# A change to a kernel

A Trainium2 kernel in raw Bass. Each change is traced through the code before it is run; then its result is given, and at the end why.

## The inputs

From the reference program:

~~~python
D_MODEL = 1024
BATCH = 1
SEQ = 1024
DEPTH = 1
N_META = 16
GRID_W = 64
HEAD_DIM = 64
N_Q_HEADS = 8
N_KV_HEADS = 2
GQA_GROUP = N_Q_HEADS // N_KV_HEADS
ATTN_WIDTH = N_Q_HEADS * HEAD_DIM
KV_WIDTH = N_KV_HEADS * HEAD_DIM
FOURIER_GROUPS = 8
FOURIER_GROUP_DIM = 64
FOURIER_WIDTH = FOURIER_GROUPS * FOURIER_GROUP_DIM
MIX_WIDTH = FOURIER_WIDTH + ATTN_WIDTH
IN_WIDTH = 2 * FOURIER_WIDTH + ATTN_WIDTH + 2 * KV_WIDTH + ATTN_WIDTH
SPLIT_POINTS = (FOURIER_WIDTH, 2 * FOURIER_WIDTH, 2 * FOURIER_WIDTH + ATTN_WIDTH,
                2 * FOURIER_WIDTH + ATTN_WIDTH + KV_WIDTH,
                2 * FOURIER_WIDTH + ATTN_WIDTH + 2 * KV_WIDTH)
Q_BLOCK = 128
ROPE_THETA = 10000.0
AXIS_ROT_DIM = HEAD_DIM // 2
AXIS_N_FREQ = AXIS_ROT_DIM // 2
EPS = 1e-6
ATT_HEADS = 8
ATT_WIDTH = ATT_HEADS * HEAD_DIM
CONV_GROUPS = 8
CONV_WIDTH = D_MODEL - ATT_WIDTH
CONV_K = 3
FFN_CONV_K = 3
D_FF = 2816
RMS_EPS = 1e-6
_drawn_inputs = setup_inputs
def setup_inputs(seed=0):
    out = dict(first_inputs(seed))
    for name, value in second_inputs(seed + 1).items():
        if name != "x":
            out[name + "_2"] = value
    return out
def setup_inputs(seed=0):
    import zlib
    import numpy as np
    out = dict(_drawn_inputs(seed))
    spreads = {}
    factors = {'b_fmix': 4.271, 'q_norm_g': 8.0, 'k_norm_g': 8.0}
    for name, (base, spread) in spreads.items():
        noise = np.random.default_rng([zlib.crc32(name.encode()), seed]).standard_normal(out[name].shape)
        drawn = base * np.exp(spread * noise) if base else spread * noise
        out[name] = __import__('jax').numpy.asarray(drawn.astype(out[name].dtype))
    for name, factor in factors.items():
        out[name] = (out[name] * factor).astype(out[name].dtype)
    return out
~~~

## The kernel

This version passes the check below. Parts that the changes do not touch are left out, as marked.

~~~python
from contextlib import ExitStack
import concourse.bass as bass
import numpy as np
from concourse import mybir
F32 = mybir.dt.float32
F32R = mybir.dt.float32r
ALU = mybir.AluOpType
ACT = mybir.ActivationFunctionType
AX = mybir.AxisListType.X
P = 128
D = 1024
KT = D // P
# ... lines 13 to 21 left out
FW = 512
# ... lines 23 to 59 left out
UNIT = 2 * KT * 3
HALF_UNIT = UNIT // 2
COVER = 20
AHEAD = 3 * UNIT + COVER
LAST = 20
# ... lines 65 to 98 left out
def spread(total, parts):
    return [total * (i + 1) // parts - total * i // parts for i in range(parts)]
def stick_tile(i):
    h, t = divmod(i, TT)
# ... lines 103 to 113 left out
def apportion(total, weights):
    bounds = [round(total * sum(weights[:i]) / sum(weights)) for i in range(len(weights) + 1)]
# ... lines 116 to 119 left out
def mix_slices():
    out = [[0, 0, 0] for _ in range(STEPS + 2)]
    for s, size in enumerate(SEGMENTS):
        first = 2 * TT * s - 1 if s else 0
        end = 2 * TT * (s + 1) - 2 if s < 3 else STEPS + 2
        total = UNIT * size - COVER + (HALF_UNIT if s < 3 else -LAST)
        for i, m in zip(range(first, end), apportion(total, [beside_share(i) for i in range(first, end)])):
# ... lines 127 to 185 left out
HT = FT // 2
STEPS_DOWN = 7 * HT
D1, D5, D6, D2, D7, D3, D4 = range(7)
F_BLOCKS = (((0, 0),), ((1, 0), (1, 1)), ((0, 0),), ((0, 1),), ((1, 1),), ((0, 1),), ((1, 1),))
W_BLOCKS = (((0, 0),), ((0, 1),), ((1, 1),), ((1, 0),), ((1, 1), (0, 1)), ((1, 1),), ())
F_SUM_TURN = {D5: 0, D6: 1, D7: 2, D3: 3}
W_SUM_TURN = {D5: 0, D6: 1, D2: 2, D7: 3}
def landed(q, blocks):
    return 16 + 16 * sum(len(blocks[x // HT]) for x in range(q % 4, q + 1, 4))
def f_summed(q):
    return SUMS + HT * F_SUM_TURN[q // HT] + q % HT + 1
def w_summed(q, n):
    return WEIGHT_SUMS + HT * W_SUM_TURN[n] + q % HT + 1
# ... lines 199 to 204 left out
def w_low(q):
    if q < 4:
        return "up_lo", OPERANDS + q + 1
    if q < HT:
        return "up_lo", OPERANDS + 6 + 2 * (q - 4)
    return "dn_w_lo", q - HT + 1
# ... lines 211 to 227 left out
up_in0 up_in1 up_sum up_hi up_lo up_used up_copy up_whole up_bank t_sum t_hi t_lo
dn_mm dn_sq dn_w_lo up_c up_s up_g up_f f_out f_stored
""".split()
def two_block_kernel(nc, a, const, scratch, out):
    ctx = ExitStack()
    with ctx:
        S = {name: ctx.enter_context(nc.semaphore(name)) for name in SEMS}
        TM = tm_signals()
# ... lines 236 to 360 left out
        FSUMS = at("ffn_mid_sums", [P, HT, FW], R1 + 8192)
        GL = at("last_gain", [P, D], R1 + 13824)
        JUNK3 = at("junk3", [P, FW], R1 + 14848)
        WT2 = at("w_down_sums", [P, HT, FW], R1 + 16384)
# ... lines 365 to 367 left out
        WRL = at("w_down_raw", [P, 4, 2 * FW], R2 + 17408)
# ... lines 369 to 411 left out
        def f_source(eng, q):
            n, i = divmod(q, HT)
            if n in F_SUM_TURN:
                eng.wait_ge(S["t_sum"], f_summed(q))
                return down_raw(q)[:, 0:FW] if n == D7 else FSUMS[:, i, :]
            eng.wait_ge(S[f"rows_in{q % 4}"], landed(q, F_BLOCKS))
            return down_raw(q)[:, 0:FW]
        def w_source(eng, q):
            n, i = divmod(q, HT)
            if n in (D5, D6, D7, D4):
                eng.wait_ge(S["up_sum"], w_summed(q, D2 if n == D4 else n))
            else:
                eng.wait_ge(S[f"rows_in{4 + q % 4}"], landed(q, W_BLOCKS))
            return WRL[:, q % 4, 0:FW] if n in (D2, D7, D3) else WT2[:, i, :]
# ... lines 426 to 470 left out
                r = DH * (g % 2)
                sp.dma_start(WBD[r:r + DH, g // 2, r:r + DH], a["w_fmix"][0, g]).then_inc(S["cw_in"], 16)
        @block.sync
        def _(sp):
            sp.dma_start(IDENT[:, :], const["ident"]).then_inc(S["consts"], 16)
            sp.dma_start(GROW[:, :], a["norm_g"][0, :].rearrange("(k p) -> k p", p=P)).then_inc(S["consts"], 16)
            sp.dma_start(XALL[:, 1, :], x_tile(1)).then_inc(S["rows_in1"], 16)
            up = a["w_up_2"][0].rearrange("(k p) n -> p k n", p=P)
            for n, c in enumerate(ORDER):
                if c == 2:
                    small_loads(sp)
                if c == C_BR:
                    sp.wait_ge(S["vh_set"], HEADS)
                    sp.wait_ge(S["vh_hi"], HEADS)
                    for b in range(2):
                        sp.wait_ge(S[f"at_st{b}"], 16 * (PAIRS // 4 * 3 // 2))
                    for f in range(3):
                        sp.dma_start(ATR[:, f, :], scratch["att"][P * f:P * f + P, :]).then_inc(S["as_in"], 16)
                if c == C_BR + 1:
                    sp.wait_ge(S["z_mm"], STEPS)
                    sp.wait_ge(S["cv_st"], 64)
                    for f in range(4):
                        sp.dma_start(CTR[:, f, :], scratch["conv"][P * f:P * f + P, :]).then_inc(S["ct_in"], 16)
                if n >= 2:
                    sp.wait_ge(S["w_split"], n - 1)
                if c >= C_UP:
                    sp.dma_start(WS[:, n % 2, 0:WCH].rearrange("p (k n) -> p k n", k=KT),
                                 up[:, :, (c - C_UP) * FF:(c - C_UP) * FF + P]).then_inc(S[f"w_staged{n % 2}"], 16)
                    continue
                width, parts = w_dram[c]
                for first, src in parts if c else ():
                    size = int(np.prod(src.shape[1:]))
                    dst = WS[:, n % 2, first:first + size]
                    if len(src.shape) == 3:
                        dst = dst.rearrange("p (k n) -> p k n", k=src.shape[1])
                    sp.dma_start(dst, src).then_inc(S[f"w_staged{n % 2}"], 16)
                if c < 2:
                    for t in ((3,), (5, 7))[c]:
                        sp.dma_start(XALL[:, t, :], x_tile(t)).then_inc(S[f"rows_in{t}"], 16)
            for c in range(C_UP + 2, C_UP + 4):
                f, g = divmod(c - C_UP, 2)
                sp.wait_ge(S["w_split"], c - 1)
                sp.dma_start(WS[:, c % 2, 0:WCH].rearrange("p (k n) -> p k n", k=KT),
                             up[:, :, P * f + FF * g:P * f + FF * g + P]).then_inc(S[f"w_staged{c % 2}"], 16)
            def load_pair(m):
                if m == 0:
                    sp.wait_ge(S["w_split"], C_UP + 4)
                elif m == 1:
                    sp.wait_ge(S["w_used"], C_UP + 2)
                else:
                    sp.wait_ge(S["up_lo"], 7 * (m - 1))
                for g in range(2):
                    first = FF * g + P * (CLASSIC + m)
                    dst = RAW2[:, g, :] if m % 2 else WS[:, g, 0:WCH]
                    sp.dma_start(dst.rearrange("p (k n) -> p k n", k=KT), up[:, :, first:first + P])\
                        .then_inc(S[f"up_in{m % 2}"], 16)
            def store_mid(f):
                sp.wait_ge(S["up_f"], f + 2)
                sp.dma_start(scratch["ffn_mid"][P * f:P * f + P, :], FFS[:, f % 2, :]).then_inc(S[f"spill{f % 2}"], 16)
            down = a["w_down_2"][0]
            def load_f(q):
                n, i = divmod(q, HT)
                if q < 2:
                    sp.wait_ge(S["up_lo"], 7 * (FAST - 1))
                elif q < 4:
                    sp.wait_ge(S["up_used"], fast_done(FAST - 1, S3))
                else:
                    sem, value = f_low(q - 4)
                    sp.wait_ge(S[sem], value)
                for x, (h, g) in enumerate(F_BLOCKS[n]):
                    j = i + HT * g
                    sp.wait_ge(S[f"spill{j % 2}"], GATES_OUT + 16 * (j // 2 + 1))
                    sp.dma_start(down_raw(q)[:, FW * x:FW * x + FW], scratch["ffn_mid"][P * j:P * j + P, FW * h:FW * h + FW])\
                        .then_inc(S[f"rows_in{q % 4}"], 16)
            def load_w(q):
                n, i = divmod(q, HT)
                if q < HT:
                    sp.wait_ge(S["up_used"], fast_done(FAST - 1, S1 if q < 8 else S2))
                if q == HT:
                    sp.wait_ge(S["up_lo"], OPERANDS)
# ... lines 551 to 556 stand in the diff
                    sp.dma_start(dst, down[P * j:P * j + P, FW * h:FW * h + FW]).then_inc(S[f"rows_in{4 + q % 4}"], 16)
            load_pair(0)
            load_pair(1)
            store_mid(0)
            load_pair(2)
            store_mid(1)
            for m in range(3, FAST):
                load_pair(m)
                store_mid(m - 1)
            load_f(0)
            load_f(1)
            store_mid(FT - 3)
            for q in range(4):
                load_w(q)
            store_mid(FT - 2)
            load_f(2)
            load_f(3)
            for q in range(4, 8):
                load_f(q)
                load_w(q)
            store_mid(FT - 1)
            for q in range(8, STEPS_DOWN):
                load_f(q)
                load_w(q)
        @block.gpsimd
        def _(pool):
            def split(c, s, hi, lo, width, staged, free, used="w_used"):
                pool.wait_ge(S[f"w_staged{s}"], staged)
                if free is not None:
                    pool.wait_ge(S[used], free)
                w = width - 8
                pool.tensor_tensor(hi[:, w:width], WS[:, s, w:width], ZERO[:, :], ALU.add)
                pool.tensor_scalar(hi[:, 0:w], WS[:, s, 0:w], 1.0, 0.0, ALU.mult, ALU.add).then_inc(S["w_hi"], 1)
                pool.wait_ge(S["w_hi"], c + 1)
                pool.tensor_tensor(lo[:, 0:width], WS[:, s, 0:width], plain(hi[:, 0:width]),
                                   ALU.subtract).then_inc(S["w_split"], 1)
            pool.memset(ONE[:, 1:2], 1.0).then_inc(S["zero_set"], 1)
            pool.memset(ZERO[:, :], 0.0).then_inc(S["zero_set"], 1)
            pool.wait_ge(S["zero_set"], 2)
            peeled = C_KV + 4
            staged = [0, 0]
            for c in range(peeled):
                staged[c % 2] += 16 * len(w_dram[c][1])
                if c == C_FIN:
                    pool.wait_ge(S["v_chain"], REFINE * 3)
                elif c == C_DFT:
                    pool.wait_ge(S["fold_sum"], 2)
                elif c == C_DFT + 2:
                    pool.wait_ge(S["fold_sum"], 8)
                split(c, c % 2, *slot(c), w_dram[c][0], staged[c % 2], c - 3 if c >= 4 else None)
            pool.wait_ge(S["tm_free"], T_KV)
            pool.memset(plain(VV[:, TT, :, :]), 0.0).then_inc(S["vv_set"], 1)
            pool.memset(plain(VV[:, 0:TT, :, DH:2 * DH]), 1.0).then_inc(S["vv_set"], 1)
            pool.wait_ge(S["vv_set"], 2)
            pool.memset(plain(VV[0:META, TT, :, DH:2 * DH]), 1.0).then_inc(S["vv_set"], 1)
            pool.memset(plain(VV[META_LO:META_LO + META, TT, :, DH:2 * DH]), 1.0).then_inc(S["vv_set"], 1)
            pool.wait_ge(S["vv_set"], 4)
            def run(c_from, c_to, parts):
                whole = (c_to - c_from) // 4 * 4
                if whole:
                    with pool.Fori(0, whole // 4) as i:
                        for k in range(4):
                            c = c_from + k
                            split(i * 4 + c, c % 2, *slot(c), WCH,
                                  i * (32 * parts) + (staged[c % 2] + 16 * parts * (k // 2 + 1)), i * 4 + (c - 3))
                    for x in range(2):
                        staged[x] += 8 * parts * whole
                for c in range(c_from + whole, c_to):
                    staged[c % 2] += 16 * parts
                    split(c, c % 2, *slot(c), WCH, staged[c % 2], c - 3)
            run(peeled, C_OUT + 3, 1)
            pool.wait_ge(S["w_split"], C_OUT + 3)
            def gated(p):
                row, _, buf = pair_place(p)
                b = p // 2
                pool.wait_ge(S["o_bank"], p + 1)
                pool.wait_ge(S[f"gate_in{b % 2}"], 16 * (b // 2 + 1))
                pool.tensor_tensor(OT[row, buf, :], OT[row, buf, :], AG[row, b % 2, PAIR * (p % 2):PAIR * (p % 2) + PAIR],
                                   ALU.mult).then_inc(S["o_out"], 1)
            def gated_lo(p):
                row, col, buf = pair_place(p)
                pool.wait_ge(S["o_hi"], p + 1)
                pool.tensor_tensor(MIXA[row, 1, p // 8, col], OT[row, buf, :], plain(MIXA[row, 0, p // 8, col]),
                                   ALU.subtract).then_inc(S["o_lo"], 1)
            pool.wait_ge(S["pr_t"], KTILES + TT)
            pool.memset(plain(PTM[:, :]), 0.0).then_inc(S["pt_zero"], 1)
            pool.wait_ge(S["pt_zero"], 1)
            for i in range(STEPS):
                t = slice(P * (i % 4), P * (i % 4) + P)
                pool.wait_ge(S["pt_hi"], 3 * i + 3)
                if i >= 7:
                    pool.wait_ge(S["o_out"], (i - 7) // 2 + 1)
                if i >= 10:
                    pool.wait_ge(S["o_lo"], (i - 10) // 2 + 1)
                pool.tensor_scalar(PTM[META_VLO:META_VLO + META, t], plain(PTM[0:META, t]), 1.0, 0.0,
                                   ALU.mult, ALU.add).then_inc(S["pt_meta"], 1)
                pool.wait_ge(S["pt_meta"], i + 1)
                if i == 1:
                    run(C_OUT + 3, C_OUT + 4, 1)
                    pool.wait_ge(S["w_split"], C_OUT + 4)
                if i >= 6 and i % 2 == 0:
                    gated((i - 6) // 2)
                if i >= 9 and i % 2:
                    gated_lo((i - 9) // 2)
            gated(PAIRS - 3)
            gated_lo(PAIRS - 4)
            gated(PAIRS - 2)
            gated_lo(PAIRS - 3)
            gated(PAIRS - 1)
            gated_lo(PAIRS - 2)
            gated_lo(PAIRS - 1)
            run(C_OUT + 4, C_BR, 1)
            run(C_BR, C_OUT2, 2)
            for n in range(C_OUT2, C_UP + 4):
                c = ORDER[n] if n < len(ORDER) else n
                staged[n % 2] += 16
                if c == C_UP + 2:
                    pool.wait_ge(S["nt_xn"], N_A4 + TT)
                if c in (C_UP, C_UP + 1):
                    split(n, n % 2, SIDE[:, c - C_UP, 0, :], SIDE[:, c - C_UP, 1, :], WCH, staged[n % 2], C_OUT2)
                else:
                    split(n, n % 2, *slot(c), WCH, staged[n % 2], c - 3)
            def weight_sums(m):
                if m:
                    pool.wait_ge(S["up_lo"], 7 * m)
                else:
                    pool.wait_ge(S["w_used"], C_UP + 2)
                pool.wait_ge(S[f"up_in{m % 2}"], 32 * (m // 2 + 1))
                a11, a12, a21, a22 = (raw_operand(m, o) for o in (A11, A12, S1, A22))
                s2, s3, s4 = (raw_operand(m, o) for o in (S2, S3, S4))
                pool.tensor_tensor(s3, a11, a21, ALU.subtract).then_inc(S["up_sum"], 1)
                pool.wait_ge(S["up_sum"], 4 * m + 1)
                pool.tensor_tensor(a21, a21, a22, ALU.add).then_inc(S["up_sum"], 1)
                pool.wait_ge(S["up_sum"], 4 * m + 2)
                pool.tensor_tensor(s2, a21, a11, ALU.subtract).then_inc(S["up_sum"], 1)
                pool.wait_ge(S["up_sum"], 4 * m + 3)
                pool.tensor_tensor(s4, a12, s2, ALU.subtract).then_inc(S["up_sum"], 1)
            def operand_lo(m, o):
                hi, lo = fast_slot(o)
                pool.wait_ge(S["up_hi"], fast_done(m, o))
                pool.tensor_tensor(lo, raw_operand(m, o), plain(hi), ALU.subtract).then_inc(S["up_lo"], 1)
            for m in range(FAST):
                weight_sums(m)
                for o in range(7):
                    operand_lo(m, o)
            def down_f_lo(q):
                pool.wait_ge(S["t_hi"], SUMS + q + 1)
                pool.tensor_tensor(FS[:, q % 4, 1, :], f_source(pool, q), plain(FS[:, q % 4, 0, :]),
                                   ALU.subtract).then_inc(S["up_lo"], 1)
            def down_w_lo(q):
                hi, lo = fast_slot(q % 8)
                pool.wait_ge(S["up_hi"], OPERANDS + q + 1)
# ... lines 709 to 717 stand in the diff
            def settle(nt=0, tm=0, fm=0):
                for name, count in (("nt_free", 2 * nt), ("tm_free", tm), ("fm_free", fm)):
                    if count:
                        pe.wait_ge(S[name], count)
            def three(dst, sh, sl, mh, ml, first, last, skip_group_check=False):
                pe.matmul(dst, sh, mh, start=first, stop=False, skip_group_check=skip_group_check)
                pe.matmul(dst, sh, ml, start=False, stop=False, skip_group_check=skip_group_check)
                return pe.matmul(dst, sl, mh, start=False, stop=last, skip_group_check=skip_group_check)
            def transpose_tile(n, n0, first_use, rows=P):
                pe.wait_ge(S["nt_xn"], n + 1)
                if n - first_use >= 2:
                    pe.wait_ge(S["nt_free"], 2 * (n - 1))
                for h in range(2):
                    for k in range(4 * h, 4 * h + 4):
                        ins = pe.transpose(pair_tiles(n % 2)[:, k, 0:rows], XN[first_use][0:rows, n % 2, P * k:P * k + P],
                                           IDENT[0:rows, 0:rows])
                    ins.then_inc(S["nt_mm"], 1)
            def tm_units(t0, units, c0, chunks, ncols, stat, before=None, after=None, follows=False, lead=1,
                         paired=True):
                def part(u, j):
                    n, ins = t0 + u, None
                    if j == 0:
                        if before is not None:
                            before(u)
                        if u >= 4 or follows:
                            pe.wait_ge(S["tm_free"], n - 3)
                    if u == 0:
                        pe.wait_ge(S["w_split"], turn_of(c0 + j) + 1)
                    mh, ml = slot(c0 + j)
                    for q in range(WCH // ncols):
                        k = j * (WCH // ncols) + q
                        sh, sl = stat(u, k)
                        ins = three(PB[0:sh.shape[1], tm_bank(n), 0:ncols], sh, sl, mh[:, q * ncols:(q + 1) * ncols],
                                    ml[:, q * ncols:(q + 1) * ncols], k == 0, k == KT - 1)
                    if u == units - 1:
                        ins.then_inc(S["w_used"], 1)
                    elif j == chunks - 1:
                        ins.then_inc(S["tm_mm"], 1)
                for j in range(chunks):
                    for u in range(lead):
                        part(u, j)
                if after is not None:
                    for u in range(lead):
                        after(u)
                for u in range(lead, units - 2 if paired else units):
                    for j in range(chunks):
                        part(u, j)
                    if after is not None:
                        after(u)
                if not paired:
                    return
                for j in range(chunks):
                    part(units - 2, j)
                    part(units - 1, j)
                if after is not None:
                    after(units - 2)
                    after(units - 1)
            def fm_unit(c, mov, banks, between=None, halves=range(2)):
                pe.wait_ge(S["w_split"], c + 1)
                sh, sl = slot(c)
                for h in halves:
                    for k in range(KT):
                        mh, ml = mov(k, h)
                        ins = three(PB[:, 2 * banks + h, :], sh[:, P * k:P * k + P], sl[:, P * k:P * k + P],
                                    mh, ml, k == 0, k == KT - 1)
                        if h == 1 and k == KT - 1:
                            ins.then_inc(S["w_used"], 1)
                        elif c == C_AGATE + 3 and k == KT - 1:
                            ins.then_inc(S["gate3_half"], 1)
                        if between is not None:
                            between(KT * h + k)
            pe.wait_ge(S["consts"], 32)
            def first_tile(t):
                transpose_tile(N_A1 + FIRST_TILES.index(t), N_A1, N_A1, tokens_of(t)[1])
            def fin_unit(n):
                f, c = FIN[n]
                if c == 0:
                    pe.wait_ge(S["w_split"], C_FIN + f + 1)
                if f == 0 and c:
                    pe.wait_ge(S["nt_free"], 2 * (2 * c + 3))
# ... lines 798 to 947 left out
            def scores(i, parts=range(3)):
                h, t = divmod(i, TT)
# ... lines 950 to 1031 left out
            def mix(count):
                nonlocal at_unit, at_matmul
                for _ in range(count):
                    h, m = divmod(at_matmul, UNIT // 2)
                    k, x = divmod(m, 3)
                    if at_matmul == 0:
                        pe.wait_ge(S["w_split"], C_MIX + at_unit + 1)
                    if m == 0 and at_unit:
                        sem, value = mix_free(at_unit - 1, h)
                        pe.wait_ge(S[sem], value)
# ... lines 1042 to 1201 left out
            def down_tile(q, t):
                n, i = divmod(q, HT)
                bank = (0 if n in (D5, D2, D3) else 4) + t
                if i == 0:
# ... lines 1206 to 1209 left out
                    elif n in (D6, D2):
                        pe.wait_ge(S["up_copy"], PARTS + 4 * (n == D2) + t + 1)
                    else:
                        pe.wait_ge(S["up_whole"], PARTS + {D7: 0, D3: 4, D4: 8}[n] + t + 1)
                sh, sl = (FS[:, q % 4, x, P * t:P * t + P] for x in range(2))
                start = n in (D1, D5, D2, D3)
                return three(PB[:, bank, :], sh, sl, *fast_slot(q % 8), start and i == 0, i == HT - 1,
                             skip_group_check=not start)
            def down_operands(q):
                for sem, value in (f_low(q), w_low(q)):
                    pe.wait_ge(S[sem], value)
            for q in range(STEPS_DOWN - 4):
# ... lines 1222 to 1225 left out
            for t in range(4):
                for q in range(STEPS_DOWN - 4, STEPS_DOWN):
# ... lines 1228 to 1232 left out
                    elif q == STEPS_DOWN - 1:
                        ins.then_inc(S["dn_mm"], 1)
        @block.scalar
        def _(act):
# ... lines 1237 to 1261 left out
            def ready(n):
                name, value = TM[n]
                act.wait_ge(S[name], value)
            for t in (0, TT, 2, 4, 6):
                act.dma_start(XALL[0:tokens_of(t)[1], t, :], x_tile(t)).then_inc(S[f"rows_in{t}"], 16)
# ... lines 1267 to 1273 left out
            def first_square(t):
                rows = tokens_of(t)[1]
                act.wait_ge(S[f"rows_in{t}"], 16)
# ... lines 1277 to 1449 left out
            def load_a_gate(b):
                h, c = divmod(b, 2)
# ... lines 1452 to 1523 left out
            def load_residual(m):
                c, u = divmod(m, TT)
# ... lines 1526 to 1649 left out
            def split_hi(raw, hi, f, loaded, value, done):
                act.wait_ge(S[loaded], value)
                act.activation(hi[:, f, :], raw[:, f, :], ACT.Copy).then_inc(S[done], 1)
# ... lines 1653 to 1712 left out
            def mix_out(m):
                c, u = divmod(m, TT)
# ... lines 1715 to 1758 left out
            def operand_hi(m, o):
# ... lines 1760 to 1763 left out
                if o in SUM_TURN:
                    act.wait_ge(S["up_sum"], 4 * m + SUM_TURN[o])
# ... lines 1766 to 1846 left out
            for q in range(6, STEPS_DOWN):
# ... lines 1848 to 1852 left out
                if q in (HT * (D2 + 1) + 6, HT * (D7 + 1) + 6, HT * (D3 + 1) + 5):
                    n = q // HT - 1
                    turn = {D2: 1, D7: 2, D3: 3}[n]
                    for t in range(4):
                        act.wait_ge(S["up_whole"], PARTS + 4 * turn + t + 1)
                        source, col = {D2: (Y2[:, t, 0:FW], 8 + t), D7: (Y2[:, 4 + t, FW:D], 12 + t),
# ... lines 1859 to 1864 left out
            for t in range(4):
                if t < 3:
                    act.wait_ge(S["dn_mm"], t + 1)
                else:
                    act.wait_ge(S["w_used"], C_DOWN + STEPS_DOWN)
# ... lines 1870 to 1879 left out
        def _(v):
# ... lines 1881 to 1896 left out
            def ready(n):
                name, value = TM[n]
                v.wait_ge(S[name], value)
# ... lines 1900 to 2158 left out
            def residual(m):
                c, u = divmod(m, TT)
# ... lines 2161 to 2293 left out
                v.wait_ge(S["as_hi"], f + 1)
                v.tensor_tensor(ATC[1][:, f, :], ATR[:, f, :], plain(ATC[0][:, f, :]), ALU.subtract).then_inc(S["as_done"], 1)
            for f in range(KT):
                v.wait_ge(S["gl_sig"], f + 1)
                v.wait_ge(S["br_mm"], f + 1)
                v.tensor_tensor(MT[:, 1, :], pair(branch_pair(f, 0)), GLD[:, f % 2, 1, :], ALU.mult).then_inc(S["mg_free"], 1)
                v.wait_ge(S["w_used"], C_BR + f + 1)
                if f:
                    v.wait_ge(S["mr_done"], f)
                v.tensor_tensor(MT[:, 0, :], pair(branch_pair(f, 1)), GLD[:, f % 2, 0, :], ALU.mult).then_inc(S["mg_free"], 1)
                v.wait_ge(S["mg_free"], 2 * f + 2)
                v.tensor_tensor(MT[:, 0, :], MT[:, 0, :], MT[:, 1, :], ALU.add).then_inc(S["mg_t"], 1)
                v.wait_ge(S["mr_hi"], f + 1)
                v.tensor_tensor(MR[:, 1, f, :], MT[:, 0, :], plain(MR[:, 0, f, :]), ALU.subtract).then_inc(S["mr_done"], 1)
            v.wait_ge(S["gains_in"], 64)
            for s in range(TT + LAG):
                if s >= LAG:
                    lo_of_tile(N_A4 + s - LAG, A4, P * (s - LAG))
                refine_pair(s)
                if s < TT:
                    link(v.scalar_tensor_tensor(out=Y[:, s, :], in0=Y[:, s, :], scalar=RX[:, s:s + 1], in1=GP[:, :],
                                                op0=ALU.mult, op1=ALU.mult))
                    v.wait_ge(S[f"res_in{s % 2}"], X1_IN + 16 * (s // 2 + 1))
                    v.tensor_tensor(Y[:, s, :], Y[:, s, :], XRR[:, s % 2, :], ALU.add).then_inc(S["x2_out"], 1)
                if 1 <= s <= TT:
                    t = s - 1
                    normalise(N_A4, t, Y[:, t, :], RX[:, 8 + t:9 + t])
            v.sem_inc(S["up_f"], 1)
            def quarter(k, h, x):
                return plain(A4[:, x, 4 * k:4 * k + 4, FW * h:FW * h + FW])
            def summed(op, x):
                return TRAW[:, op, x, :, :]
            def difference(op, of, less):
                mark(v.tensor_tensor(summed(op, 1), quarter(*of, 0), quarter(*less, 0), ALU.subtract))
                link(v.tensor_tensor(summed(op, 0), quarter(*of, 1), quarter(*less, 1), ALU.subtract))
                v.tensor_tensor(summed(op, 1), summed(op, 1), summed(op, 0), ALU.add).then_inc(S["t_sum"], 1)
            def less_sum(op, of, less, after):
                v.wait_ge(S["t_sum"], after)
                link(v.tensor_tensor(summed(op, 1), quarter(*of, 0), summed(less, 1), ALU.subtract))
                v.tensor_tensor(summed(op, 1), summed(op, 1), quarter(*of, 1), ALU.add).then_inc(S["t_sum"], 1)
            def less_parts(op, of, less):
                mark(v.tensor_tensor(summed(op, 1), quarter(*of, 0), plain(TSUM[:, less, 0, :, :]), ALU.subtract))
                link(v.tensor_tensor(summed(op, 0), quarter(*of, 1), plain(TSUM[:, less, 1, :, :]), ALU.subtract))
                v.tensor_tensor(summed(op, 1), summed(op, 1), summed(op, 0), ALU.add).then_inc(S["t_sum"], 1)
            def sum_lo(n, op):
                v.wait_ge(S["t_hi"], n + 1)
                v.tensor_tensor(TSUM[:, op, 1, :, :], summed(op, 1), plain(TSUM[:, op, 0, :, :]), ALU.subtract).then_inc(S["t_lo"], 1)
            def taps(f, g, source, done):
                w1, w0 = (VEC[:, x, f + FT * g:f + FT * g + 1] for x in (1, 0))
                n = 2 * f + g + 1
                v.wait_ge(S["up_c"], n)
                v.scalar_tensor_tensor(out=UB[:, g, 1:N_TOK], in0=source[:, 0:N_TOK - 1], scalar=w1,
                                       in1=UB[:, g, 1:N_TOK], op0=ALU.mult, op1=ALU.add).then_inc(S["up_s"], 1)
                v.wait_ge(S["up_s"], n)
                v.scalar_tensor_tensor(out=UB[:, g, 2:N_TOK], in0=source[:, 0:N_TOK - 2], scalar=w0,
                                       in1=UB[:, g, 2:N_TOK], op0=ALU.mult, op1=ALU.add).then_inc(S[done], 1)
            def classic_taps(f, g):
                taps(f, g, pair((2 * f + g + 2) % 4), "fm_free")
            def gated_mid(f):
                v.wait_ge(S["up_g"], f + 1)
                if f >= 2:
                    v.wait_ge(S[f"spill{f % 2}"], GATES_OUT + 16 * (f // 2))
                v.tensor_tensor(FFS[:, f % 2, :], UB[:, 0, :], UB[:, 1, :], ALU.mult).then_inc(S["up_f"], 1)
            def whole(m, to, i, sem, value):
                bank = PB[:, quadrants(m)[to], :]
                v.wait_ge(S[sem], value)
                v.tensor_tensor(bank, bank, part_copy(m, i), ALU.add).then_inc(S["up_whole"], 1)
            def down_f_sum(q):
                n, i = divmod(q, HT)
                raw, total = down_raw(q), FSUMS[:, i, :]
                v.wait_ge(S[f"rows_in{q % 4}"], landed(q, F_BLOCKS))
                if n == D5:
                    ins = v.tensor_tensor(total, raw[:, 0:FW], raw[:, FW:2 * FW], ALU.add)
                elif n == D6:
                    sem, value = f_low(q - HT)
                    v.wait_ge(S[sem], value)
                    ins = v.tensor_tensor(total, total, raw[:, 0:FW], ALU.subtract)
                elif n == D7:
                    ins = v.tensor_tensor(raw[:, 0:FW], raw[:, 0:FW], total, ALU.subtract)
                else:
# ... lines 2374 to 2390 stand in the diff
                                ALU.subtract).then_inc(S["t_lo"], 1)
            def down_w_lo(q):
                hi, lo = fast_slot(q % 8)
                v.wait_ge(S["up_hi"], OPERANDS + q + 1)
                v.tensor_tensor(lo, w_source(v, q), plain(hi), ALU.subtract).then_inc(S["dn_w_lo"], 1)
            v.wait_ge(S["x2_stored"], 16 * TT)
            v.wait_ge(S["nt_free"], 2 * (N_A4 + TT))
            difference(0, (0, 1), (0, 0))
            less_sum(1, (1, 1), 0, 1)
            sum_lo(0, 0)
            sum_lo(1, 1)
            classic_taps(0, 0)
            classic_taps(0, 1)
            difference(2, (1, 1), (0, 1))
            gated_mid(0)
            sum_lo(2, 2)
            less_parts(3, (1, 0), 1)
            sum_lo(3, 3)
            classic_taps(1, 0)
            classic_taps(1, 1)
            for m in range(FAST):
                v.wait_ge(S["up_copy"], 4 * m + 1)
                whole(m, (0, 0), 0, "up_used", fast_done(m, A12))
                gated_mid(CLASSIC + m - 1)
                whole(m, (1, 1), 1, "up_copy", 4 * m + 4)
                if m == FAST - 1:
                    down_f_lo(0)
                    down_f_lo(1)
                whole(m, (0, 1), 2, "up_used", fast_done(m, S4))
                if m == FAST - 1:
                    down_f_lo(2)
                    down_f_lo(3)
                whole(m, (1, 0), 3, "up_used", fast_done(m, A22))
                v.wait_ge(S["up_whole"], 4 * m + 4)
                for g in range(2):
                    taps(CLASSIC + m, g, fast_tile(m, g), "up_bank")
            gated_mid(FT - 1)
            def collect(n, t):
                turn = {D6: 0, D2: 1, D7: 2, D3: 3}[n]
                left, right = Y2[:, t, 0:FW], Y2[:, t, FW:D]
                below = Y2[:, 4 + t, FW:D]
                v.wait_ge(S["w_used"], C_DOWN + HT * (n + 1))
                if n == D6:
                    v.wait_ge(S["up_copy"], PARTS + 4 + t + 1)
                    ins = v.tensor_tensor(right, PB[:, 4 + t, :], below, ALU.add)
                elif n == D2:
                    ins = v.tensor_tensor(left, PB[:, t, :], left, ALU.add)
                elif n == D7:
                    v.wait_ge(S["up_whole"], PARTS + t + 1)
                    ins = v.tensor_tensor(below, PB[:, 4 + t, :], below, ALU.add)
                else:
                    ins = v.tensor_tensor(right, PB[:, t, :], right, ALU.add)
                ins.then_inc(S["up_whole"], 1)
            def weigh(m, cols, n):
                v.wait_ge(S["dn_sq"], n)
                mark(v.tensor_tensor(Y2[:, m, cols], Y2[:, m, cols], GL[:, cols], ALU.mult))
            def squares_of(m, count):
                v.tensor_tensor(SS[:, m:m + count], SS[:, m:m + count], SS[:, 8 + m:8 + m + count],
                                ALU.add).then_inc(S["rs_ss"], 1)
            def last(m, cols):
                v.wait_ge(S[f"res_in{m % 2}"], X2_IN + 32 * (m // 4 + 1))
                v.scalar_tensor_tensor(out=Y2[:, m, cols], in0=Y2[:, m, cols], scalar=RSTD[:, m:m + 1],
                                       in1=XF[:, m % 4, cols], op0=ALU.mult, op1=ALU.add).then_inc(S["f_out"], 1)
            lower, upper, every = slice(0, FW), slice(FW, D), slice(0, D)
            v.wait_ge(S["gains_in"], 80)
            for q in range(HT - 1, STEPS_DOWN):
# ... lines 2457 to 2464 stand in the diff
                for n in (D6, D2, D7, D3):
                    if q == HT * (n + 1) + 3:
                        for t in range(4):
                            collect(n, t)
                for t in range(4):
                    if q == HT * (D7 + 1) + 4 + t:
                        weigh(t, lower, t + 1)
                    if q == HT * (D7 + 1) + 8 + t:
                        weigh(4 + t, upper, 4 + t + 1)
                if q == HT * (D3 + 1) + 6:
                    v.wait_ge(S["dn_sq"], 12)
                    squares_of(0, 4)
                if q == HT * (D3 + 1) + 7:
                    for t in range(4):
                        weigh(t, upper, 12)
                if q == HT * (D3 + 1) + 8:
                    refine(P, 0, 4, 1.0 / D, RSTD)
                    v.wait_ge(S["v_chain"], chain[0])
                    last(0, every)
            for m in range(1, 4):
                last(m, every)
            for t in range(4):
                m = 4 + t
                v.wait_ge(S["dn_sq"], 12 + t + 1)
                squares_of(m, 1)
                mark(v.tensor_tensor(Y2[:, m, lower], PB[:, 4 + t, :], GL[:, lower], ALU.mult))
                refine(P, m, 1, 1.0 / D, RSTD)
                v.wait_ge(S["v_chain"], chain[0])
                for cols in (lower, upper) if t == 3 else (every,):
                    last(m, cols)
def weight_chunks(a, const):
    def token_major(w, first, n, order=None):
        per = WCH // n
        v = w.rearrange("(k p) n -> p k n", p=P)
        return [(WCH, [(0, v[:, per * j:per * j + per, first:first + n])]) for j in order or range(KT // per)]
    def feature_tile(w, first):
        return (WCH, [(0, w.rearrange("(k p) n -> p k n", p=P)[:, :, first:first + P])])
    w1, w2 = a["w_in"][0], a["w_in_2"][0]
    out = [feature_tile(w1, P * f) for f in range(4)]
    out += [(2 * HALF, [(0, const["dft_main"][i])]) for i in range(4)]
    out += token_major(w1, 1536, 256)
    out += [feature_tile(w1, FW + P * f) for f in range(4)]
    out += token_major(w1, 1024, FW)
    out += [feature_tile(w1, GATE1 + P * f) for f in range(4)]
    halves = [k // 2 for k in MIX_ORDER[::2]]
    out += token_major(a["w_out"][0], 0, FW, halves) + token_major(a["w_out"][0], FW, FW, halves)
    out += token_major(w2, 1024, FW)
    first = {"q": 0, "k": 512, "cb": 1536, "cc": 2048, "cx": 2560, "ga": 3072, "gc": 4096}
    out += [feature_tile(w2, first[kind] + P * f) for kind, f in MIX]
    branches = [a[k][0].rearrange("(k p) n -> p k n", p=P) for k in ("w_att_branch_2", "w_conv_branch_2")]
    out += [(WCH, [(FW * i, b[:, :, P * f:P * f + P]) for i, b in enumerate(branches)]) for f in range(KT)]
    out += token_major(a["w_out_2"][0], 0, FW) + token_major(a["w_out_2"][0], FW, FW)
    assert len(out) == C_UP
    return out
def constants():
    ident = np.eye(P, dtype=np.float32)
    q, k = np.arange(P)[:, None], np.arange(P)[None, :]
    causal = np.where(k < q, 0.0, NEG).astype(np.float32)
    grid, axis = 64, 16
    j = np.arange(N_TOK)
    row, col = j // grid - (N_TOK // grid) // 2, j % grid - grid // 2
    freqs = 1.0 / (10000.0 ** (np.arange(axis) * 2.0 / (2 * axis)))
    ang = np.concatenate([row[:, None] * freqs, col[:, None] * freqs], axis=-1)
    cos, sin = np.repeat(np.cos(ang), 2, axis=1), np.repeat(np.sin(ang), 2, axis=1)
    sin[:, 0::2] *= -1.0
    rope = np.zeros((P, 2, KTILES, DH), np.float32)
    rope[:, 0, TT] = 1.0
    for t in range(TT):
        rope[:, 0, t], rope[:, 1, t] = cos[P * t:P * t + P], sin[P * t:P * t + P]
    c = np.arange(DH)
    ang = 2 * np.pi * (np.outer(c, c) % DH) / DH
    channel = np.zeros((P, 2, P), np.float32)
    for g in range(2):
        s = slice(DH * g, DH * g + DH)
        channel[s, 0, s], channel[s, 1, s] = np.cos(ang), np.sin(ang)
    main = np.zeros((4, P, 2, HALF), np.float64)
    tail = np.zeros((P, 4, HALF), np.float64)
    for kind in range(2):
        place = np.concatenate([np.arange(HALF) + kind, np.arange(HALF + kind, -1 + kind, -1)])
        for h in range(2):
# ... lines 2545 to 2579 left out
~~~

## The check

Each version is built for the chip and then run in the instruction-level simulator with its race detector on. The run must end, and the outputs must be finite and agree with the reference within bounds. A version can fail by a data race, a semaphore race, a deadlock, NaN or inf, wrong values, a read of memory that it has not written, or a refusal by the build. The simulator fills memory that was never written with NaN and refuses most reads of bytes that still belong to an earlier tile. The race detector takes semaphore waits and drains, with what follows from them, as order. Queue order serves between TensorE's matmuls and transposes, except in the row-tile case below; on another engine it does not order a compute instruction's write after an earlier compute instruction's read, whatever the distance. It also counts as data races, when nothing orders them, two engines on one PSUM bank and 32-partition quadrant, reads included; two matmuls from different row tiles of one tiling mode into one bank and quadrant; and two Pool instructions in which different Q7 cores both read or both write the same 16 partitions, the cores being counted from each operand's start partition. A wait on an engine's compute instruction covers its earlier compute instructions. Most reads of SBUF or PSUM bytes last written under another tensor's name are refused, padding included.

## Change 1, to the kernel above

~~~diff
--- before.py
+++ after.py
@@ -551,6 +551,8 @@
                 if q >= 4:
                     sem, value = w_low(q - 4)
                     sp.wait_ge(S[sem], value)
+                if (q - 4) // HT == D2:
+                    sp.wait_ge(S["up_sum"], w_summed(q - 4, D2))
                 for x, (g, h) in enumerate(W_BLOCKS[n]):
                     j = i + HT * g
                     dst = WT2[:, i, :] if n == D1 else WRL[:, q % 4, FW * x:FW * x + FW]
@@ -709,9 +711,23 @@
                 pool.tensor_tensor(lo, w_source(pool, q), plain(hi), ALU.subtract).then_inc(S["up_lo"], 1)
             for q in range(4):
                 down_w_lo(q)
+            def down_w_sum(q):
+                n, i = divmod(q, HT)
+                raw, total = WRL[:, q % 4, :], WT2[:, i, :]
+                pool.wait_ge(S[f"rows_in{4 + q % 4}"], landed(q, W_BLOCKS))
+                if n == D7:
+                    ins = pool.tensor_tensor(raw[:, 0:FW], raw[:, 0:FW], raw[:, FW:2 * FW], ALU.subtract)
+                else:
+                    sem, value = w_low(q - HT)
+                    pool.wait_ge(S[sem], value)
+                    ins = pool.tensor_tensor(total, raw[:, 0:FW], total, ALU.subtract)
+                ins.then_inc(S["up_sum"], 1)
             for q in range(4, HT):
                 down_f_lo(q)
                 down_w_lo(q)
+            for q in range(HT, STEPS_DOWN):
+                if q // HT in W_SUM_TURN:
+                    down_w_sum(q)
         @block.tensor
         def _(pe):
             n_nt, n_tm, n_fm = 0, 0, 0
@@ -2374,17 +2390,6 @@
                     v.wait_ge(S["t_sum"], f_summed(HT * D7 + i))
                     ins = v.tensor_tensor(total, raw[:, 0:FW], total, ALU.subtract)
                 ins.then_inc(S["t_sum"], 1)
-            def down_w_sum(q):
-                n, i = divmod(q, HT)
-                raw, total = WRL[:, q % 4, :], WT2[:, i, :]
-                v.wait_ge(S[f"rows_in{4 + q % 4}"], landed(q, W_BLOCKS))
-                if n == D7:
-                    ins = v.tensor_tensor(raw[:, 0:FW], raw[:, 0:FW], raw[:, FW:2 * FW], ALU.subtract)
-                else:
-                    sem, value = w_low(q - HT)
-                    v.wait_ge(S[sem], value)
-                    ins = v.tensor_tensor(total, raw[:, 0:FW], total, ALU.subtract)
-                ins.then_inc(S["up_sum"], 1)
             def down_f_lo(q):
                 v.wait_ge(S["t_hi"], SUMS + q + 1)
                 v.tensor_tensor(FS[:, q % 4, 1, :], f_source(v, q), plain(FS[:, q % 4, 0, :]),
@@ -2457,8 +2462,6 @@
                 if q + 1 < STEPS_DOWN:
                     if (q + 1) // HT in F_SUM_TURN:
                         down_f_sum(q + 1)
-                    if (q + 1) // HT in W_SUM_TURN:
-                        down_w_sum(q + 1)
                 if q >= HT:
                     down_f_lo(q)
                     down_w_lo(q)
~~~

### Trace

1. The diff, hunk by hunk.
 - SP, `load_w`: for `(q - 4) // HT == D2` an added wait on `up_sum` at `w_summed(q - 4, D2)`, before the load into WRL slot `q % 4`.
 - Pool: `down_w_sum` is defined there. It reads WRL and WT2, writes WT2 or WRL, waits on `rows_in4..7`, `up_lo` or `dn_w_lo`, and increments `up_sum`.
 - Pool: after the `q = 4..HT-1` loop, a new loop calls it for q from HT where `q // HT in W_SUM_TURN`.
 - Vector: the definition of `down_w_sum` is removed.
 - Vector: its call for `q + 1` is removed from the main loop.

2. The numbers. D_FF 2816 gives 22 tiles, so HT = 11 and STEPS_DOWN = 77. The stages are D1 q 0-10, D5 11-21, D6 22-32, D2 33-43, D7 44-54, D3 55-65, D4 66-76. Pool sums q = 11..54 without a gap. The turns D5:0, D6:1, D2:2, D7:3 match that order: q = 11 raises `up_sum` to WEIGHT_SUMS + 1, q = 33 to WEIGHT_SUMS + 23, q = 43 to + 33 and q = 54 to + 44. `w_summed` gives the same values (D2, i = 0: 22 + 0 + 1).

3. Can `up_sum` now be met by different increments? Its printed earlier increments are the four per `weight_sums(m)` on Pool, and all precede this loop in Pool's stream. The added ones come from Pool too, so one engine now raises the semaphore where two did. The value of WEIGHT_SUMS is left out, but the number and order of increments is unchanged. The suspicion closes.

4. Is the operand legal on Pool? All operands are SBUF tensors on 128 partitions starting at partition 0: `raw[:, 0:FW]`, `raw[:, FW:2 * FW]`, `total`. The Trainium skill's PSUM page forbids PSUM to GpSimd, and none of these is PSUM. Subtraction in fp32 is already used by `weight_sums`. Each core works on its own 16 partitions of every operand, so no two cores share partitions. Operand order is identical to the removed text, so values are unchanged.

5. D5, first trip q = 11, slot 3, i = 0. The sum reads WT2[0], which the DMA of `load_w(0)` wrote; Pool's own `down_w_lo(0)` took `rows_in4` at `landed(0)` through `w_source`. It overwrites WT2[0]. ACT and Pool read those bytes for D1. `w_low(0)` is `up_lo` at OPERANDS + 1, raised by Pool's `down_w_lo(0)` after it waited on `up_hi` at OPERANDS + 1. Both readers are finished. For q = 15, `w_low(4)` is OPERANDS + 6: four weight lows, then f low (+5), then w low (+6). For q = 21, `w_low(10)` is OPERANDS + 18, the last of that loop. Exact.

6. D6 and D2 rewrite WT2. q = 22 waits `w_low(11)` = `dn_w_lo` at 1, and Vector's `down_w_lo(11)` itself waited `up_sum` for D5 and `up_hi`. Thus Pool's read of the D5 sum also follows its own write by a semaphore path. q = 33 waits `w_low(22)` = `dn_w_lo` at 12, and q = 43 waits for 22. Each closes ACT's and Vector's reads of the prior sum before the overwrite. After q = 43 nothing printed writes WT2, so D4 at q = 66..76 finds the D2 sum, waited for by `w_summed(q, D2)`.

7. Can SP reload WRL while Pool still reads it? The four stages differ.
 - D5 and D6: `load_w(q + 4)` waits `w_low(q)`, and that low waited `up_sum` for q. Pool's read of raw is therefore finished.
 - D7: the low reads the difference in raw and waits `up_sum` too. At q = 44 Pool reads both halves and writes the first; the reload at 48 follows `dn_w_lo` at 34, which follows the sum.
 - D2: `w_source` takes only `rows_in` and raw, so `dn_w_lo` says nothing about Pool's sum. On Vector the sum preceded `down_w_lo` in the queue; on Pool that cover is lost. The added wait has to supply it. For q = 37, (37 - 4) // 11 = 3 = D2, value WEIGHT_SUMS + 23, Pool's q = 33. For q = 47, 43 // 11 = 3, value + 33, Pool's q = 43. For q = 36, 32 // 11 = 2 and for q = 48, 44 // 11 = 4: no wait, and those are the D6 and D7 cases above. All eleven D2 reads are covered, including reloads 44..47 that belong to D7.

8. Could Pool's `rows_in` wait be met by a later DMA? A later increment on `rows_in{4 + q % 4}` comes only from `load_w(q + 4)`, which by step 7 is issued after Pool's sum for q. D7 has two DMAs on one semaphore, 32 in total, and `landed` counts both, so Pool waits for the full count, as the Trainium skill's DMA page requires. `w_source` for D2 on Vector also lies before `dn_w_lo`, which gates the reload.

9. Pool's write in D7 after an earlier Pool read of the same slot: q = 40 reads slot 0, q = 44 writes it. Between them SP waits `up_sum` for 40, loads, and Pool waits `rows_in4`. The order is by semaphores, not by Pool's queue. ACT's and Vector's reads of slot 0 at q = 40 are closed by `w_low(40)`.

10. What left Vector with the block? Its waits were `rows_in`, and `up_lo` or `dn_w_lo` at `w_low(q - HT)`. Vector's `down_w_lo` keeps `up_hi` and the wait inside `w_source`, so its WT2 or WRL read stays guarded. Its write to the lo half of slot `q % 8` rests on `up_hi`. `down_f_sum` ran before `down_w_sum` for the same q and carries its own `rows_in` and `f_low` waits. For FSUMS, the first write at q = 11 follows a load gated by `f_low(7)`, never by the removed call. The ACT lines that wait before writing hi are left out, but they are not altered.

11. Deadlock? Pool at q needs load q and the low of q - 11. SP at q needs lows of q - 4 and, for D2, Pool's sum of q - 4. Vector's low at q needs Pool's sum for q. Every arrow but one points to the same or a smaller q, and at one q the order is load, sum, hi, lo; the one is Vector's `down_f_sum(q + 1)`, ahead of its lows at q, which waits for load q + 1, and that load needs only lows up to q - 3 and Pool's sums up to q - 4. SP's interleaved `load_f(q)` needs `f_low(q - 4)`, also smaller. At the start, Pool reaches q = 11 only after lows 4..10, which do not depend on any sum. Vector at q = 10 no longer sums weights, and its low at 11 waits for Pool, which has no wait on Vector for q = 11..21. No cycle forms.

12. Weighing. The riskiest new access is Pool's read of raw WRL in D2 against SP's reload four steps later; `sp.wait_ge(S["up_sum"], w_summed(q - 4, D2))` closes it for all of 33..43. The WT2 overwrites are closed by `w_low(q - HT)`. No fault is found in the printed lines; the forecast is that the check passes.

Verdict before the run: it passes the check (chance of passing: 93 in 100).

### Result

The version passed the check. It also gave the right result on a Trainium2 chip.

## Why change 1 passed

A near version failed with a data race:

~~~text
RaceCondition: Single-core race (core 0)
WRITE(w_down_raw_169) without proper synchronization with prior op READ(w_down_raw_169) which is Pool instruction #671, but this WRITE is only synchronized with Pool instructions through #670. The current op is SDMA packets on HWDGE queue of SP (qSPDynamicHW) engines 0,1,2,3,4,5,6,7,8,9,10,11,12,13,14,15 (#270 on engine 0).
Prior Instruction I-2293 :  PL TensorTensor wait:S[dn_w_lo]>=12 out=[dt.float32@w_down_sums_165_set:[[5632, 128], [1, 512]]] in=[dt.float32@w_down_raw_169_set+1024:[[4096, 128], [1, 512]], dt.float32@w_down_sums_165_set:[[5632, 128], [1, 512]]] op=AluOpType.subtract  update:S[up_sum]++1
[cut]
~~~

From that version to this one:

~~~diff
--- before.py
+++ after.py
@@ -552,4 +552,6 @@
                     sem, value = w_low(q - 4)
                     sp.wait_ge(S[sem], value)
+                if (q - 4) // HT == D2:
+                    sp.wait_ge(S["up_sum"], w_summed(q - 4, D2))
                 for x, (g, h) in enumerate(W_BLOCKS[n]):
                     j = i + HT * g
~~~

The risk lies in D2. Its low part reads raw WRL: `w_source` waits only for `rows_in`, so `dn_w_lo` for q says nothing about Pool's `down_w_sum(q)` reading the same slot. In the parent both ran on Vector, with `down_w_sum(q + 1)` called one trip before `down_w_lo(q + 1)`, so the `w_low(q - 4)` wait in `load_w` covered the sum as an earlier Vector instruction. Moving the sum to Pool removes that cover.

The near version lacks only `if (q - 4) // HT == D2` and its `up_sum` wait. Its message names Pool I-2293: `dn_w_lo` >= 12 is `w_low(22)`, so q = 33, and raw offset 1024 is slot 1, as 33 % 4 = 1. The racing SP DMA write is likely `load_w(37)`; the message does not print its q. Here q = 37 waits for WEIGHT_SUMS + 23, raised by exactly that instruction, and q = 47 for + 33.

D5, D6 and D7 need no such line, because their lows wait for `up_sum` first. The deciding rule, that a wait on an engine's compute instruction covers that engine's earlier compute instructions, and another engine's only where further waits or drains lead to them, comes from the check's text; the message shows it with "only synchronized with Pool instructions through #670". The chip run of this version was right; the near version on a chip is not run.

The trace in hindsight. Step 7 decided it: it found the lost Vector cover and counted the added wait over q = 37..47, eleven reads.

Step 11 is false in "Vector's low at q needs Pool's sum for q": among the summed stages this holds for D5, D6 and D7 only; D2 waits for `rows_in`, as step 7 says. Also in step 11, "Pool at q needs load q and the low of q - 11" fails for D7, whose branch has no low wait. Both overstate dependences, so the absence of a cycle still stands.

Steps 3 and 10 rest partly on left-out lines: the value of WEIGHT_SUMS, the body of `f_low` and the ACT lines. The passing run settles those doubts for the simulator, and the chip run gave the right result.

To carry over. When a read of a DMA-reloaded buffer moves to another engine, check for every stage whether the semaphore gating the reload still follows that read, or covered it only because an instruction later on the old engine raised it.
